# A change to a kernel

A Trainium2 kernel in Tile for eight cores. Each change is traced through the code before it is run; then its result is given, and at the end why.

## The inputs

From the reference program:

~~~python
D_MODEL = 2048
BATCH = 1
SEQ = 256
DEPTH = 1
CHUNK = 64
Q_BLOCK = 128
CONV_WIDTH = D_MODEL // 2
CONV_GROUPS = 8
CONV_K = 3
V_DIM = 128
N_HEADS = (D_MODEL - CONV_WIDTH) // V_DIM
QK_NOPE = 128
QK_ROPE = 64
Q_RANK = 768
KV_RANK = 512
ATTN_WIDTH = N_HEADS * V_DIM
MIX_WIDTH = CONV_WIDTH + ATTN_WIDTH
IN_WIDTH = 3 * CONV_WIDTH + Q_RANK + KV_RANK + QK_ROPE
D_FF = 4 * D_MODEL
ROPE_THETA = 10000.0
EPS = 1e-6
NEG_INF = -1e30
kernel_name = "hybrid_conv_mla_sandwich_block"
_drawn_inputs = setup_float32
def setup_float32(seed: int = 0) -> dict:
    key = jax.random.key(0)
    ks = jax.random.split(key, 17)
    def w(k, shape, fan_in):
        return jax.random.normal(k, shape, jnp.float32) * (fan_in ** -0.5)
    def gain(k, n):
        return 1.0 + 0.05 * jax.random.normal(k, (DEPTH, n), jnp.float32)
    return {
        "x": jax.random.normal(ks[0], (BATCH, SEQ, D_MODEL), jnp.float32),
        "pre_mix_g": gain(ks[1], D_MODEL),
        "w_in": w(ks[2], (DEPTH, D_MODEL, IN_WIDTH), D_MODEL),
        "conv_w": w(ks[3], (DEPTH, CONV_K, CONV_WIDTH), CONV_K),
        "q_norm_g": gain(ks[4], Q_RANK),
        "w_uq": w(ks[5], (DEPTH, Q_RANK, N_HEADS * (QK_NOPE + QK_ROPE)), Q_RANK),
        "kv_norm_g": gain(ks[6], KV_RANK),
        "w_ukv": w(ks[7], (DEPTH, KV_RANK, N_HEADS * (QK_NOPE + V_DIM)), KV_RANK),
        "conv_out_g": gain(ks[8], CONV_WIDTH),
        "attn_out_g": gain(ks[9], ATTN_WIDTH),
        "w_o": w(ks[10], (DEPTH, MIX_WIDTH, D_MODEL), MIX_WIDTH),
        "post_mix_g": gain(ks[11], D_MODEL),
        "pre_mlp_g": gain(ks[12], D_MODEL),
        "w_up": w(ks[13], (DEPTH, D_MODEL, D_FF), D_MODEL),
        "w_down": w(ks[14], (DEPTH, D_FF, D_MODEL), D_FF),
        "post_mlp_g": gain(ks[15], D_MODEL),
    }
def setup_float32(seed=0):
    import zlib
    import numpy as np
    out = dict(_drawn_inputs(seed))
    spreads = {}
    factors = {}
    for name, (base, spread) in spreads.items():
        noise = np.random.default_rng([zlib.crc32(name.encode()), seed]).standard_normal(out[name].shape)
        drawn = base * np.exp(spread * noise) if base else spread * noise
        out[name] = __import__('jax').numpy.asarray(drawn.astype(out[name].dtype))
    for name, factor in factors.items():
        out[name] = (out[name] * factor).astype(out[name].dtype)
    return out
def setup_inputs():
    return {k: jnp.asarray(v).astype(jnp.bfloat16) for k, v in setup_float32(0).items()}
~~~

## The kernel

This version passes the check below. Lines that stand in the diff are not repeated here, as marked.

~~~python
import contextlib
import math
import numpy as np
import ml_dtypes
import concourse.bass as bass
from concourse import mybir
BF = mybir.dt.bfloat16
F32 = mybir.dt.float32
ACTF = mybir.ActivationFunctionType
ALU = mybir.AluOpType
AX = mybir.AxisListType
ET = mybir.EngineType
ALL = ("core_a", "core_b", "hbm")
EPS = 1e-6
def input_shard_spec():
    return {
        "conv_w": (None, None, ALL),
        "w_uq": (None, None, ALL),
        "w_ukv": (None, None, ALL),
        "conv_out_g": (None, ALL),
        "attn_out_g": (None, ALL),
        "w_o": (None, None, ALL),
        "post_mix_g": (None, ALL),
        "w_up": (None, None, ALL),
        "w_down": (None, ALL, None),
    }
def _consts():
    lay = {}
    parts = {0: [], 1: []}
    pos = [0, 0]
    def put(g, name, arr):
        r, c = arr.shape
        a = np.zeros((128, c), np.float32)
        a[:r] = arr
        parts[g].append(a)
        lay[name] = (g, pos[g], pos[g] + c, r)
        pos[g] += c
    p = np.arange(256, dtype=np.float32)
    inv = np.power(np.float32(10000.0), -np.arange(0, 64, 2, dtype=np.float32) / np.float32(64.0)).astype(np.float32)
    ang = p[None, :] * inv[:, None]
    cos, sin = np.cos(ang), np.sin(ang)
    cos64 = np.concatenate([cos, cos], 0)
    sin64 = np.concatenate([-sin, sin], 0)
    dup = np.zeros((84, 128), np.float32)
    swp = np.zeros((84, 128), np.float32)
    for j in range(64):
        for h in (0, 64):
            dup[20 + j, h + j] = 1
            swp[20 + (j + 32) % 64, h + j] = 1
    put(0, "dup", dup)
    put(0, "swp", swp)
    put(0, "cosd", np.concatenate([cos64, cos64], 0))
    put(0, "sind", np.concatenate([sin64, sin64], 0))
    sw = np.zeros((128, 135), np.float32)
    for r in range(8):
        for t in range(16):
            sw[16 * r + t, 7 + 8 * t] = 1
    q = np.arange(128)
    put(1, "selw", sw)
    put(1, "sel2", (q[:, None] // 8 == q[None, :] // 8).astype(np.float32))
# ... lines 61 to 68 stand in the diff
        for j in range(2):
            for q in range(84):
# ... lines 71 to 83 stand in the diff
    G8 = [list(range(8))]
    def sync_dep(a, b):
        tc.add_manual_dep(a.ins, b.ins.name, mybir.DependencyInfo(mybir.DependencyClass.Sync, mybir.DependencyReason.DATA), reason="pace")
    with contextlib.ExitStack() as stack:
        sb = stack.enter_context(tc.sbuf_pool(name="sb", bufs=1))
        pp = stack.enter_context(tc.psum_pool(name="ps", bufs=1))
        early = contextlib.ExitStack()
        cur = [early.enter_context(tc.sbuf_pool(name="early", bufs=1))]
        def M(name, shape, dt=BF):
            return sb.tile(shape, dt, name=name)
        def S(name, shape, dt=BF, tag=None):
            return cur[0].tile(shape, dt, name=name, tag=tag or name)
# ... lines 96 to 102 stand in the diff
        yo = M("yo", [128, 8, 64])
        mr_ = [[M(f"mr{h}{j}", [128, 512]) for j in range(4)] for h in range(2)]
        og = M("og", [128, 2, 8, 256])
        recvs = [cg, sg, cvg, *atg, *yg, yo, *mr_[0], *mr_[1], og]
        stack.enter_context(tc.manual_schedule(engines={ET.PE, ET.DVE, ET.Activation, ET.Pool, ET.SP}))
        ident = M("ident", [128, 128])
        grow1 = S("grow1", [16, 128])
        nc.scalar.dma_start(out=grow1[:], in_=ins["pre_mix_g"][0, :].rearrange("(k p) -> k p", p=128))
        nc.scalar.dma_start(out=ident[:], in_=d_id[:, :])
        nc.scalar.preload_act_table_set("natural_log_exp_and_others")
        xs = [S(f"x{h}", [128, 2048]) for h in range(2)]
        for h in range(2):
            for q in range(2):
                nc.sync.dma_start(out=xs[h][:, q * 1024:(q + 1) * 1024], in_=x[0, h * 128:(h + 1) * 128, q * 1024:(q + 1) * 1024])
        pid = nc.sync.partition_id()
        pidv = nc.vector.partition_id()
        chain = []
        def ld(o, i, depth=4):
            d = nc.sync.dma_start(out=o, in_=i)
            if len(chain) >= depth:
                sync_dep(d, chain[-depth])
            chain.append(d)
            return d
        wc = S("wc", [128, 16, 256])
        for q in (3, 0, 1, 2):
# ... lines 128 to 145 stand in the diff
        ld(cb[1][:], d_cb[1][:, :])
        xo = M("xo", [128, 2, 256])
        for h in range(2):
            nc.sync.dma_start(out=xo[:, h, :], in_=x[0, bass.ds(pid * 16 + 128 * h, 16), :].rearrange("t (j f) -> (t j) f", j=8))
        gpr = M("gpr", [8, 256])
        nc.sync.dma_start(out=gpr[:], in_=ins["post_mlp_g"][0, :].rearrange("(j f) -> j f", j=8))
        wup = M("wup", [128, 16, 1024])
        for q in range(16):
            ld(wup[:, q:(q + 1), :], ins["w_up"][0, q * 128:(q + 1) * 128, :].rearrange("(k p) f -> p k f", p=128))
        wdn = M("wdn", [128, 8, 2048])
        for j in range(4):
            for q in range(4):
                ld(wdn[:, q * 2:(q + 1) * 2, j * 512:(j + 1) * 512], ins["w_down"][0, q * 256:(q + 1) * 256, j * 512:(j + 1) * 512].rearrange("(k p) f -> p k f", p=128))
        ones = M("ones", [128, 128])
        nc.gpsimd.memset(ones[:], 1.0)
        eps = M("eps", [128, 1], F32)
        nc.gpsimd.memset(eps[:], EPS)
        eps2 = M("eps2", [128, 1], F32)
        nc.gpsimd.memset(eps2[:], EPS * EPS)
        zero = M("zero", [128, 1], F32)
        nc.gpsimd.memset(zero[:], 0.0)
        lsc = M("lsc", [128, 1], F32)
        nc.gpsimd.memset(lsc[:], 0.5 * math.log(1.0 / 192.0))
        grow2 = S("grow2", [24, 128])
        nc.gpsimd.memset(grow2[:], 0.0)
        grq = S("grq", [1, 1344])
        nc.gpsimd.memset(grq[:, 1280:1344], 1.0)
        nc.gpsimd.dma_start(out=grq[:, 0:768], in_=ins["q_norm_g"][:, :])
        nc.gpsimd.dma_start(out=grq[:, 768:1280], in_=ins["kv_norm_g"][:, :])
        nc.gpsimd.dma_start(out=grow2[0:16, :], in_=ins["pre_mlp_g"][0, :].rearrange("(k p) -> k p", p=128))
        nc.gpsimd.dma_start(out=grow2[16:18, :], in_=ins["post_mix_g"][0, :].rearrange("(k p) -> k p", p=128))
        nc.gpsimd.dma_start(out=grow2[18:19, :], in_=ins["conv_out_g"][:, :])
        nc.gpsimd.dma_start(out=grow2[19:20, :], in_=ins["attn_out_g"][:, :])
        nc.gpsimd.dma_start(out=grow2[20:23, :], in_=ins["conv_w"][0, :, :])
        identf = M("identf", [128, 128], F32)
        nc.gpsimd.tensor_copy(identf[:], ident[:])
        idE = S("idE", [128, 128], F32)
        nc.gpsimd.tensor_scalar(idE[:], ident[:], EPS / 2048, None, ALU.mult)
        nc.gpsimd.memset(wkv[:, 0, :], 0.0)
        nc.gpsimd.memset(wkv[:, 6, :], 0.0)
        nc.gpsimd.memset(wq[:, 9, :], 0.0)
        nc.gpsimd.dma_start(out=wq[0:12, 9, 0:192], in_=ins["w_uq"][0, 756:768, :])
        nc.gpsimd.dma_start(out=wkv[12:84, 0, :], in_=ins["w_ukv"][0, 0:72, :])
        nc.gpsimd.dma_start(out=wkv[0:20, 6, :], in_=ins["w_ukv"][0, 492:512, :])
        mlr = M("mlr", [1, 384])
        nc.gpsimd.memset(mlr[:], 0.0)
        nc.gpsimd.memset(mlr[:, 0:64], 1.0)
        nc.gpsimd.memset(mlr[:, 320:384], -1e30)
        def C(name):
            g, a, b, r = lay[name]
            return cb[g][:r, a:b]
        cnt = [0]
        def rsqrt(o, i, scale, n=128, bias=None, p0=0):
            cnt[0] += 1
            t = S(f"lnt{cnt[0]}", [128, o.shape[-1]], F32, tag="lnt%d_%d" % (o.shape[-1], cnt[0] % 2))
            nc.scalar.activation(t[p0:p0 + n, :], i, ACTF.Ln, bias=eps[p0:p0 + n, :], scale=scale)
            if bias is None:
                nc.scalar.activation(o, t[p0:p0 + n, :], ACTF.Exp, scale=-0.5)
            else:
                nc.scalar.activation(o, t[p0:p0 + n, :], ACTF.Exp, scale=-0.5, bias=bias)
        cc = stack.enter_context(tc.collective(replica_groups=G8, shared_outs=[t[:] for t in recvs], sems=19))
        sems = list(cc.sems)
        def bc(dst, src, pat, kind="repeat"):
            s = sems.pop(0)
            inc = cc.remote_dma_broadcast_einops(dst, src, remote_sem=s, **{kind: pat})
            cc.wait_inc(s, inc, acquire=[dst])
        def warm(b, n, w=128):
            pw = P(b, [128, 128])
            for _ in range(n):
                nc.tensor.matmul(pw[:, 0:w], ones[:], ones[:, 0:w], start=True, stop=True)
        warm(6, 32)
        gps = P(7, [128, 16], BF)
        nc.tensor.transpose(gps[:], grow1[:], ident[0:16, 0:16])
        gA = M("gA", [128, 16], F32)
        nc.vector.tensor_copy(gA[:], gps[:])
# ... lines 221 to 227 stand in the diff
        gB = M("gB", [128, 24], F32)
        def tr(h, b):
            hs = slice(h * 128, (h + 1) * 128)
            for k in range(4):
                kt = 4 * b + k
                nc.tensor.transpose(tb[b][:, k, hs], xs[h][:, kt * 128:(kt + 1) * 128], ident[:])
            if b == 3 or (b == 0 and h == 1):
                for k in range(4):
                    kt = 4 * b + k
                    nc.scalar.activation(hT[:, kt, hs], tb[b][:, k, hs], ACTF.Copy, scale=gA[:, kt:kt + 1])
            else:
                nc.vector.tensor_tensor(hT[:, 4 * b:4 * b + 4, hs], tb[b][:, :, hs], gA[:, 4 * b:4 * b + 4].unsqueeze(2).broadcast_to([128, 4, 128]), ALU.mult)
        def sqx(h):
            nc.scalar.activation(junk[h], xs[h][:], ACTF.Square, accum_out=ssx[:, h:h + 1])
        for h in range(2):
# ... lines 243 to 248 stand in the diff
            for j in range(2):
                nc.tensor.matmul(gps2[0:84, j:j + 1], gq1[0:1, 84 * j:84 * j + 84], ones[0:1, 0:1], start=True, stop=True)
            gps3 = P(6, [128, 24], BF)
            nc.tensor.transpose(gps3[:], grow2[:], ident[0:24, 0:24])
            nc.vector.tensor_copy(gc[:], gps2[0:84, 0:2])
# ... lines 254 to 282 stand in the diff
            nc.tensor.matmul(Rp[:, h * 128:(h + 1) * 128], ssx[:, h:h + 1].broadcast_to([128, 128]), identf[:], start=True, stop=True)
        R = S("R", [128, 256], F32)
        rsqrt(R[:], Rp[:], 1.0 / 2048)
        prq = P(7, [128, 2, 256])
        for i in range(2):
            for h in range(2):
                nc.tensor.matmul(prq[:, i, h * 128:(h + 1) * 128], ssx[:, h:h + 1].broadcast_to([128, 128]), idE[:], start=(i == 0 and h == 0), stop=False, skip_group_check=True)
        ev = S("ev", [128, 2], F32)
        nc.vector.tensor_scalar(ev[:], ssx[:], EPS / 2048, EPS * EPS, ALU.mult, ALU.add)
        gg2 = M("gg2", [128, 2], F32)
        nc.vector.tensor_copy(gg2[:], gB[:, bass.ds(pidv * 2, 2)])
        nc.vector.tensor_mul(gg2[:], gg2[:], gB[:, 16:18])
        nc.gpsimd.tensor_copy(wq[:, :, 192:224], wq[:, :, 160:192])
        nc.gpsimd.tensor_copy(wq[:, :, 224:256], wq[:, :, 128:160])
        cosR = S("cosR", [128, 256], F32)
        sinR = S("sinR", [128, 256], F32)
        nc.gpsimd.tensor_mul(cosR[:], R[:], C("cosd"))
        nc.gpsimd.tensor_mul(sinR[:], R[:], C("sind"))
        csT = S("csT", [128, 256])
        nc.gpsimd.tensor_copy(csT[0:64, :], C("cosd")[0:64, :])
        nc.gpsimd.tensor_copy(csT[64:128, :], C("sind")[64:128, :])
        R2 = S("R2", [128, 256], F32)
        nc.gpsimd.tensor_mul(R2[:], R[:], R[:])
        cgt = cg[:].rearrange("p r j f -> p (r j) f")
# ... lines 307 to 329 stand in the diff
        nc.scalar.activation(Rkv[:], lnq[:, 1, :], ACTF.Exp, scale=-0.5)
        Rq = S("Rq", [128, 256], F32)
        nc.scalar.activation(Rq[:], lnq[:, 0, :], ACTF.Exp, scale=-0.5, bias=lsc[:])
        kr1 = S("kr1", [128, 256], F32)
        kr2 = S("kr2", [128, 256], F32)
        krT = S("krT", [128, 256])
# ... lines 336 to 364 stand in the diff
            psc[a] = P(3 if a == 0 else 7, [128, nk])
            nc.tensor.matmul(psc[a][:], mlr[:, 0:128], mlr[:, 384 - nk:384], start=True, stop=False)
            nc.tensor.matmul(psc[a][:], qrT[:, qs], krT[:, 0:nk], start=False, stop=False)
            nc.tensor.matmul(psc[a][:], qT[:, qs], kT[:, 0:nk], start=False, stop=True)
            nmx = S(f"nmx{a}", [128, 1], F32)
            nc.vector.reduce_max(nmx[:], psc[a][:], AX.X, negate=True)
# ... lines 371 to 378 stand in the diff
            nc.vector.reciprocal(ri[a][:], rs[a][:])
            pn[a] = S(f"pn{a}", [128, nk])
            nc.vector.tensor_scalar(pn[a][:], pe[a][:], ri[a][:], None, ALU.mult)
            ppt[a] = P(4 if a == 0 else 0, [128, nk], BF)
# ... lines 383 to 420 stand in the diff
        nc.scalar.activation(ycs[:], be[:], ACTF.Square)
        warm(3, 12)
        pcs = P(0, [128, 256])
        nc.tensor.matmul(pcs[:], ones[:], ycs[:], start=True, stop=True)
        rc = S("rc", [128, 256], F32, tag="cosR")
        rsqrt(rc[:], pcs[:], 1.0 / 128)
        cvs = S("cvs", [128, 256])
        nc.vector.scalar_tensor_tensor(cvs[:], be[:], gB[:, 18:19], rc[:], ALU.mult, ALU.mult)
        bc(cvg[:], cvs[:], "R p f -> S p R f")
        early.close()
        cur[0] = stack.enter_context(tc.sbuf_pool(name="late", bufs=1, reuse_waits="tile"))
        sel2 = M("sel2", [128, 128], F32)
        nc.gpsimd.tensor_copy(sel2[:], C("sel2"))
        py = [P(1 + h, [128, 2, 128]) for h in range(2)]
        def wo_mm(h, k0, k1):
            for k in range(k0, k1):
                rhs = cvg[:, k, h * 128:(h + 1) * 128] if k < 8 else atg[h][:, k - 8, :]
                for ft in range(2):
# ... lines 439 to 445 stand in the diff
            ysb = ys[h][:, 0:128].bitcast(BF)
            ysq = S(f"ysq{h}", [128, 2, 128])
            nc.scalar.activation(ysq[:], py[h][:], ACTF.Square)
            for ft in range(2):
                nc.vector.tensor_scalar(ysb[:, ft * 128:ft * 128 + 128], py[h][:, ft, :], gg2[:, ft:ft + 1], None, ALU.mult)
            if h == 0:
                wo_mm(1, 0, 5)
            pys = P(3 if h == 0 else 0, [128, 1])
            for ft in range(2):
                nc.tensor.matmul(pys[:], ysq[:, ft, :], ones[:, 0:1], start=(ft == 0), stop=(ft == 1))
            nc.vector.tensor_copy(ys[h][:, 128:129], pys[:])
            bc(yg[h][:], ys[h][:], "R p f -> S p R f")
            if h == 0:
                wo_mm(1, 5, 8)
        yos = S("yos", [128, 8, 2, 2, 16])
        for h in range(2):
            for ft in range(2):
                nc.scalar.activation(yos[:, :, h, ft, :], py[h][:, ft, :].rearrange("p (s t) -> p s t", s=8), ACTF.Copy, scale=gB[:, 16 + ft:17 + ft])
# ... lines 464 to 475 stand in the diff
            ygk = yg[h][:, :, 0:128].bitcast(BF).rearrange("p r (a f) -> p r a f", a=2)
            hv = hts[h][:, ks, :].rearrange("p (r a) f -> p r a f", a=2)
            nc.vector.tensor_tensor(hv, ygk[:, k0 // 2:k1 // 2, :, :], Rys[h][:].unsqueeze(1).unsqueeze(1).broadcast_to([128, n, 2, 128]), ALU.mult)
        def h2_add(h, k0, k1):
            ks = slice(k0, k1)
            nc.vector.tensor_tensor(hts[h][:, ks, :], hts[h][:, ks, :], xg2[:, ks, h * 128:(h + 1) * 128], ALU.add)
        pb = [[P(4 + 2 * h + g, [128, 4, 128]) for g in range(2)] for h in range(2)]
        def up_mm(h, k0, k1):
            for k in range(k0, k1):
                for m in range(8):
                    nc.tensor.matmul(pb[h][m // 4][:, m % 4, :], wup[:, k, m * 128:(m + 1) * 128], hts[h][:, k, :], start=(k == 0 and m % 4 == 0), stop=(k == 15), skip_group_check=True)
        def act_fn(h):
            a = S(f"act{h}", [128, 8, 128])
            rl = S(f"rl{h}", [128, 8, 128])
            for g in range(2):
                gs = slice(4 * g, 4 * g + 4)
# ... lines 492 to 513 stand in the diff
            rj = S(f"rj{h}", [128, 16])
            nc.vector.scalar_tensor_tensor(rj[:], Rys[h][:, bass.ds(pidv * 16, 16)], 1.0, C("e16"), ALU.mult, ALU.mult, accum_out=ryo[:, h:h + 1])
        yv = yo[:].rearrange("p j (h a t) -> p j h a t", h=2, a=2)
        yp = S("yp", [128, 2, 2, 16, 8])
        for h in range(2):
            for b in range(2):
                nc.gpsimd.tensor_copy(yp[:, h, b, :, :], yv[:, :, h, b, :].rearrange("p j t -> p t j"))
        pz = P(3, [128, 2, 2, 128])
        for h in range(2):
            for b in range(2):
                nc.tensor.matmul(pz[:, h, b, :], yp[:, h, b, :, :].rearrange("p t j -> p (t j)"), ident[:], start=True, stop=True)
        pgp = P(2, [128, 256])
        nc.tensor.matmul(pgp[:], C("e8"), gpr[:], start=True, stop=True)
        acts = [act_fn(0), None]
        z = S("z", [128, 2, 256], F32)
        zj = S("zj", [128, 2, 256])
        zs = S("zs", [128, 2], F32)
        for h in range(2):
            nc.vector.scalar_tensor_tensor(z[:, h, :], pz[:, h, :, :].rearrange("p b f -> p (b f)"), ryo[:, h:h + 1], xo[:, h, :], ALU.mult, ALU.add)
# ... lines 533 to 539 stand in the diff
        nc.vector.tensor_scalar(rz1[:], pzs[:], 1.0 / 2048, EPS, ALU.mult, ALU.add)
        rz2 = S("rz2", [128, 2], F32)
        nc.vector.reciprocal(rz2[:], rz1[:])
        lz2 = S("lz2", [128, 2], F32)
        nc.scalar.activation(lz2[:], rz2[:], ACTF.Ln)
# ... lines 545 to 551 stand in the diff
            c0, c1_ = cols
            pd = P(j % 4 if bank is None else bank, [128, c1_ - c0])
            for m in range(8):
                nc.tensor.matmul(pd[:], acts[h][:, m, :], wdn[:, m, j * 512 + c0:j * 512 + c1_], start=(m == 0), stop=(m == 7))
            ms = S(f"ms{h}{j}{c0}", [128, c1_ - c0])
            if j % 2:
                nc.scalar.copy(ms[:], pd[:])
            else:
                nc.vector.tensor_copy(ms[:], pd[:])
            bc(mr_[h][j][:, c0:c1_], ms[:], "R (S t) f -> S (R t) f", kind="rearrange")
        pm = [P(4, [128, 256]), P(5, [128, 256])]
        def fsum(h, j8):
            o = selw0 + 7 - j8
            nc.tensor.matmul(pm[h][:], cb[1][:, o:o + 128], mr_[h][j8 // 2][:, (j8 % 2) * 256:(j8 % 2) * 256 + 256], start=(j8 == 0), stop=(j8 == 7))
        fin = {}
        def final_a(h):
            mj = S(f"mj{h}", [128, 256])
            mss = S(f"mss{h}", [128, 1], F32)
            nc.scalar.activation(mj[:], pm[h][:], ACTF.Square, accum_out=mss[:])
            pmg = S(f"pmg{h}", [128, 256], F32)
            nc.vector.tensor_mul(pmg[:], pm[h][:], gpost[:])
            fin[h] = (mss, pmg)
        def final_b(h):
            mss, pmg = fin[h]
            pms = P(6 + h, [128, 1])
            nc.tensor.matmul(pms[:], sel2[:], mss[:], start=True, stop=True)
            lm = S(f"lm{h}", [128, 1], F32)
            nc.scalar.activation(lm[:], pms[:], ACTF.Ln, bias=eps[:], scale=rz4[:, h:h + 1])
            rf = S(f"rf{h}", [128, 1], F32)
            nc.scalar.activation(rf[:], lm[:], ACTF.Exp, scale=-0.5, bias=lz2[:, h:h + 1])
            oo = S(f"oo{h}", [128, 256])
            nc.vector.scalar_tensor_tensor(oo[:], pmg[:], rf[:], z[:, h, :], ALU.mult, ALU.add)
            bc(og[:, h, :, :], oo[:], "R p f -> S p R f")
            nc.sync.dma_start(
                out=out[0, h * 128:(h + 1) * 128, :].rearrange("(r t) (j f) -> (t j) r f", t=16, j=8),
                in_=og[:, h, :, :])
        for j in range(4):
            down(0, j)
        down(1, 0)
        for j8 in range(6):
            fsum(0, j8)
        down(1, 1)
        for j8 in range(6, 8):
            fsum(0, j8)
        final_a(0)
        down(1, 2)
        final_b(0)
        down(1, 3, (0, 256), bank=3)
        down(1, 3, (256, 512), bank=0)
        for j8 in range(8):
            fsum(1, j8)
        final_a(1)
        final_b(1)
~~~

## The check

Each version is built for the chip and then run in the instruction-level simulator with its race detector on. The run must end, and the outputs must be finite and agree with the reference within bounds. A version can fail by a data race, a semaphore race, a deadlock, NaN or inf, wrong values, a read of memory that it has not written, or a refusal by the build. The simulator fills memory that was never written with NaN and refuses most reads of bytes that still belong to an earlier tile. Tile gives a tile its slot at its first write; tiles of one tag take their slots in the order in which the code first writes them, while other ready work may be reordered; a deadlock over slots is found when the kernel is built.

## Change 1, to the kernel above

~~~diff
--- before.py
+++ after.py
@@ -61,8 +61,9 @@
     put(1, "e8", (np.arange(8)[:, None] == q[None, :] % 8).astype(np.float32))
     put(1, "e16", (q[:, None] // 8 == np.arange(16)[None, :]).astype(np.float32))
     f = np.zeros((16, 256), np.float32)
-    f[0:16:2, 0:128] = 1.0 / 768
-    f[1:16:2, 128:256] = 1.0 / 512
+    f[0:16:2, 0:128] = 1.0
+    f[1:16:2, 128:256] = 1.0
+    sc = np.zeros((8, 84, 2), np.float32)
     cbs = [np.concatenate(parts[g], 1).astype(ml_dtypes.bfloat16) for g in range(2)]
     mk = np.zeros((8, 84, 4), np.float32)
     for c in range(8):
@@ -71,13 +72,15 @@
                 g = 168 * c + 84 * j + q
                 mk[c, q, 2 * j + 0] = g < 768
                 mk[c, q, 2 * j + 1] = 768 <= g < 1280
-    return cbs, lay, f, mk.astype(ml_dtypes.bfloat16)
+                sc[c, q, j] = 768 ** -0.5 if g < 768 else 512 ** -0.5
+    return cbs, lay, f.astype(ml_dtypes.bfloat16), sc, mk.astype(ml_dtypes.bfloat16)
 def kernel(tc, ins, outs):
     nc = tc.nc
-    cb_np, lay, f_np, mk_np = _consts()
+    cb_np, lay, f_np, sc_np, mk_np = _consts()
     d_id = nc.inline_tensor(np.eye(128, dtype=np.float32).astype(ml_dtypes.bfloat16), name="c_ident")
     d_cb = [nc.inline_tensor(cb_np[g], name=f"c_bf{g}") for g in range(2)]
     d_sqk = nc.inline_tensor(f_np, name="c_sqk")
+    d_sc = nc.inline_tensor(sc_np, name="c_sc")
     d_mk = nc.inline_tensor(mk_np, name="c_mk")
     out = outs[0]
     x = ins["x"]
@@ -96,7 +99,7 @@
         def P(b, shape, dt=F32):
             return pp.tile(shape, dt, name=f"bk{b}", tag=f"bk{b}")
         cg = M("cg", [84, 8, 2, 256])
-        sg = M("sg", [16, 256], F32)
+        sg = M("sg", [16, 512])
         cvg = M("cvg", [128, 8, 256])
         atg = [M(f"atg{h}", [128, 8, 128]) for h in range(2)]
         yg = [M(f"yg{h}", [128, 8, 129], F32) for h in range(2)]
@@ -128,18 +131,25 @@
             nc.sync.dma_start(out=wc[:, q * 4:(q + 1) * 4, :], in_=ins["w_in"][0, q * 512:(q + 1) * 512, bass.ds(pid * 168 + 2984, 256)].rearrange("(k p) f -> p k f", p=128))
         mk = S("mk", [84, 4])
         nc.sync.dma_start(out=mk[:], in_=d_mk[bass.ds(pid, 1), :, :].rearrange("o p f -> (o p) f"))
+        sqs = S("sqs", [84, 2], F32)
+        nc.sync.dma_start(out=sqs[:], in_=d_sc[bass.ds(pid, 1), :, :].rearrange("o p f -> (o p) f"))
         wq = S("wq", [84, 10, 256])
         wkv = S("wkv", [84, 7, 256])
-        ld(wq[:, 0:9, 0:192], ins["w_uq"][0, 0:756, :].rearrange("(k p) f -> p k f", p=84))
+        wv = S("wv", [128, 16, 3, 128])
+        def ld_wv(j, q):
+            return ld(wv[:, q * 4:(q + 1) * 4, j, :], ins["w_in"][0, q * 512:(q + 1) * 512, bass.ds(pid * 128 + 1024 * j, 128)].rearrange("(k p) f -> p k f", p=128))
+        for q in range(3):
+            ld_wv(2, q)
         ld(wkv[:, 1:6, :], ins["w_ukv"][0, 72:492, :].rearrange("(k p) f -> p k f", p=84))
         cb = [M(f"cb{g}", [128, cb_np[g].shape[1]]) for g in range(2)]
         ld(cb[0][:], d_cb[0][:, :])
-        sqk = M("sqk", [16, 256], F32)
+        sqk = M("sqk", [16, 256])
         nc.sync.dma_start(out=sqk[:], in_=d_sqk[:, :])
-        wv = S("wv", [128, 16, 3, 128])
-        for j in (2, 0, 1):
+        ld(wq[:, 0:9, 0:192], ins["w_uq"][0, 0:756, :].rearrange("(k p) f -> p k f", p=84))
+        gated = ld_wv(2, 3)
+        for j in (0, 1):
             for q in range(4):
-                ld(wv[:, q * 4:(q + 1) * 4, j, :], ins["w_in"][0, q * 512:(q + 1) * 512, bass.ds(pid * 128 + 1024 * j, 128)].rearrange("(k p) f -> p k f", p=128))
+                ld_wv(j, q)
         wo = M("wo", [128, 16, 256])
         for q in range(4):
             ld(wo[:, q * 4:(q + 1) * 4, :], ins["w_o"][0, q * 512:(q + 1) * 512, :].rearrange("(k p) f -> p k f", p=128))
@@ -221,7 +231,7 @@
         ssx = S("ssx", [128, 2], F32)
         hT = S("hT", [128, 16, 256])
         xg2 = M("xg2", [128, 16, 256])
-        junk = [xg2[:, 8 * h:8 * h + 8, :].rearrange("p a b -> p (a b)") for h in range(2)]
+        junk = [wdn[:, h, :] for h in range(2)]
         tb = [P(b, [128, 4, 256], BF) for b in range(4)]
         gq1 = S("gq1", [1, 168])
         gc = S("gc", [84, 2], F32)
@@ -243,6 +253,8 @@
             for b in (3, 0, 1, 2):
                 tr(h, b)
         sqx(0)
+        def xg2_evac(b):
+            nc.vector.tensor_tensor(xg2[:, 4 * b:4 * b + 4, :], tb[b][:], gB[:, 4 * b:4 * b + 4].unsqueeze(2).broadcast_to([128, 4, 256]), ALU.mult)
         def gain_cols():
             nc.vector.tensor_copy(gq1[:], grq[:, bass.ds(pidv * 168, 168)])
             gps2 = P(7, [128, 32], F32)
@@ -254,29 +266,34 @@
             nc.vector.tensor_copy(gB[:], gps3[:])
         pc = [P(4 + j, [84, 256]) for j in range(2)]
         for k in list(range(12, 16)) + list(range(0, 12)):
-            if k == 8:
+            if k == 0:
                 gain_cols()
+                xg2_evac(3)
+                xg2_evac(0)
             for j in range(2):
                 nc.tensor.matmul(pc[j][:], wc[:, k, 88 + 84 * j:172 + 84 * j], hT[:, k, :], start=(k == 12), stop=(k == 11))
         cs = S("cs", [84, 2, 256])
         csq = S("csq", [84, 2, 256])
         nc.vector.tensor_scalar(cs[:, 0, :], pc[0][:], gc[:, 0:1], None, ALU.mult)
-        nc.scalar.activation(cs[:, 1, :], pc[1][:], ACTF.Copy, scale=gc[:, 1:2])
+        sync_dep(gated, nc.scalar.activation(cs[:, 1, :], pc[1][:], ACTF.Copy, scale=gc[:, 1:2]))
         bc(cg[:].rearrange("p r j f -> p r (j f)"), cs[:].rearrange("p j f -> p (j f)"), "R p f -> S p R f")
         for j in range(2):
-            nc.scalar.activation(csq[:, j, :], pc[j][:], ACTF.Square)
+            nc.scalar.activation(csq[:, j, :], pc[j][:], ACTF.Square, scale=sqs[:, j:j + 1])
         sqx(1)
-        warm(7, 10)
+        pu = {2: P(6, [128, 256])}
+        def conv_mm(j, k0, k1):
+            for k in range(k0, k1):
+                nc.tensor.matmul(pu[j][:], wv[:, k, j, :], hT[:, k, :], start=(k == 0), stop=(k == 15))
+        conv_mm(2, 0, 4)
         pss = P(4, [2, 256])
         for j in range(2):
             nc.tensor.matmul(pss[:], mk[:, 2 * j:2 * j + 2], csq[:, j, :], start=(j == 0), stop=(j == 1))
-        ssl = S("ssl", [2, 256], F32)
-        nc.vector.tensor_copy(ssl[:], pss[:])
-        bc(sg[:], ssl[:], "R p f -> S (R p) f")
-        warm(7, 30)
-        def xg2_evac(b):
-            nc.vector.tensor_tensor(xg2[:, 4 * b:4 * b + 4, :], tb[b][:], gB[:, 4 * b:4 * b + 4].unsqueeze(2).broadcast_to([128, 4, 256]), ALU.mult)
-        for b in (3, 0, 1):
+        ssl = S("ssl", [2, 2, 256])
+        nc.vector.tensor_copy(ssl[:, 0, :], pss[:])
+        nc.vector.tensor_sub(ssl[:, 1, :], pss[:], ssl[:, 0, :])
+        bc(sg[:], ssl[:].rearrange("p a f -> p (a f)"), "R p f -> S (R p) f")
+        conv_mm(2, 4, 12)
+        for b in (1, 2):
             xg2_evac(b)
         Rp = P(5, [128, 256])
         for h in range(2):
@@ -307,23 +324,26 @@
         pkr = P(3, [128, 2, 256])
         nc.tensor.matmul(pkr[:, 0, :], C("dup"), cgt[:, 15, :], start=True, stop=True)
         nc.tensor.matmul(pkr[:, 1, :], C("swp"), cgt[:, 15, :], start=True, stop=True)
-        pkv = P(4, [128, 512])
+        pk = P(4, [128, 256])
         for t in range(7):
-            nc.tensor.matmul(pkv[:, 0:256], wkv[:, t, 0:128], cgt[:, 9 + t, :], start=(t == 0), stop=(t == 6))
-        pq = P(5, [128, 2, 256])
+            nc.tensor.matmul(pk[:], wkv[:, t, 0:128], cgt[:, 9 + t, :], start=(t == 0), stop=(t == 6))
+        pq = [P(1, [128, 256]), P(5, [128, 256])]
         def q_mm(m):
             for t in range(10):
-                nc.tensor.matmul(pq[:, m, :], wq[:, t, m * 128:(m + 1) * 128], cgt[:, t, :], start=(t == 0), stop=(t == 9))
+                nc.tensor.matmul(pq[m][:], wq[:, t, m * 128:(m + 1) * 128], cgt[:, t, :], start=(t == 0), stop=(t == 9))
+        for i in range(2):
+            for a in range(2):
+                nc.tensor.matmul(prq[:, i, :], sqk[:, i * 128:(i + 1) * 128], sg[:, a * 256:(a + 1) * 256], start=False, stop=(a == 1), skip_group_check=True)
         q_mm(1)
-        nc.tensor.matmul(prq[:, 0, :], sqk[:, 0:128], sg[:], start=False, stop=True, skip_group_check=True)
-        nc.tensor.matmul(prq[:, 1, :], sqk[:, 128:256], sg[:], start=False, stop=True, skip_group_check=True)
+        q_mm(0)
         pvr = P(0, [128, 2])
         for tt in range(2):
-            nc.tensor.matmul(pvr[:, tt:tt + 1], sg[:, tt * 128:(tt + 1) * 128], sqk[:, 128:129], start=True, stop=True)
-        q_mm(0)
+            for a in range(2):
+                nc.tensor.matmul(pvr[:, tt:tt + 1], sg[:, a * 256 + tt * 128:a * 256 + (tt + 1) * 128], sqk[:, 128:129], start=(a == 0), stop=(a == 1))
+        pv = P(2, [128, 2, 128])
         for tt in range(2):
             for t in range(7):
-                nc.tensor.matmul(pkv[:, 256 + tt * 128:384 + tt * 128], cgt[:, 9 + t, tt * 128:(tt + 1) * 128], wkv[:, t, 128:256], start=(t == 0), stop=(t == 6))
+                nc.tensor.matmul(pv[:, tt, :], cgt[:, 9 + t, tt * 128:(tt + 1) * 128], wkv[:, t, 128:256], start=(t == 0), stop=(t == 6))
         lnq = S("lnq", [128, 2, 256], F32)
         nc.scalar.activation(lnq[:], prq[:], ACTF.Ln, bias=eps2[:])
         Rkv = S("Rkv", [128, 256], F32)
@@ -336,29 +356,24 @@
         nc.vector.tensor_mul(kr1[:], pkr[:, 0, :], cosR[:])
         nc.vector.tensor_mul(kr2[:], pkr[:, 1, :], sinR[:])
         nc.vector.tensor_add(krT[:], kr1[:], kr2[:])
-        xg2_evac(2)
         qrc = S("qrc", [128, 256], F32)
-        nc.vector.tensor_mul(qrc[:], pq[:, 1, :], csT[:])
+        nc.vector.tensor_mul(qrc[:], pq[1][:], csT[:])
         lnv = S("lnv", [128, 2], F32)
         nc.vector.tensor_add(lnv[:], pvr[:], ev[:])
         rv = S("rv", [128, 2], F32)
         nc.scalar.activation(lnv[:], lnv[:], ACTF.Ln)
         nc.scalar.activation(rv[:], lnv[:], ACTF.Exp, scale=-0.5)
         kT = S("kT", [128, 256])
-        nc.vector.tensor_mul(kT[:], pkv[:, 0:256], Rkv[:])
+        nc.vector.tensor_mul(kT[:], pk[:], Rkv[:])
         qrT = S("qrT", [128, 256])
         nc.vector.tensor_mul(qrT[:], qrc[:], Rq[:])
         qT = S("qT", [128, 256])
-        nc.vector.tensor_mul(qT[:], pq[:, 0, :], Rq[:])
+        nc.vector.tensor_mul(qT[:], pq[0][:], Rq[:])
         vt = S("vt", [128, 2, 128])
         for tt in range(2):
-            nc.scalar.activation(vt[:, tt, :], pkv[:, 256 + tt * 128:384 + tt * 128], ACTF.Copy, scale=rv[:, tt:tt + 1])
-        pu = {2: P(6, [128, 256]), 0: P(1, [128, 256]), 1: P(2, [128, 256])}
-        def conv_mm(j, k0, k1):
-            for k in range(k0, k1):
-                nc.tensor.matmul(pu[j][:], wv[:, k, j, :], hT[:, k, :], start=(k == 0), stop=(k == 15))
+            nc.scalar.activation(vt[:, tt, :], pv[:, tt, :], ACTF.Copy, scale=rv[:, tt:tt + 1])
         psc, pe, rs, ri, pn, ppt, pT, po, osq, ats = ([None, None] for _ in range(10))
-        conv_mm(2, 0, 12)
+        conv_mm(2, 12, 16)
         for a in range(2):
             nk = 128 * (a + 1)
             qs = slice(a * 128, (a + 1) * 128)
@@ -371,8 +386,8 @@
             pe[a] = S(f"pe{a}", [128, nk])
             rs[a] = S(f"rs{a}", [128, 1], F32)
             nc.scalar.activation(pe[a][:], psc[a][:], ACTF.Exp, bias=nmx[:], accum_out=rs[a][:])
-        conv_mm(2, 12, 16)
-        conv_mm(0, 0, 6)
+        pu[0] = P(1, [128, 256])
+        conv_mm(0, 0, 8)
         for a in range(2):
             nk = 128 * (a + 1)
             ri[a] = S(f"ri{a}", [128, 1], F32)
@@ -383,38 +398,46 @@
             for kt in range(a + 1):
                 nc.tensor.transpose(ppt[a][:, kt * 128:(kt + 1) * 128], pn[a][:, kt * 128:(kt + 1) * 128], ident[:])
             if a == 0:
-                conv_mm(0, 6, 9)
+                conv_mm(0, 8, 11)
+        ce = S("ce", [128, 256], F32, tag="kr1")
         for a in range(2):
             nk = 128 * (a + 1)
+            if a == 1:
+                nc.vector.tensor_mul(ce[:], pu[2][:], R2[:])
             pT[a] = S(f"pT{a}", [128, nk])
             nc.vector.tensor_copy(pT[a][:], ppt[a][:])
-        conv_mm(0, 9, 12)
+        conv_mm(0, 11, 14)
         for a in range(2):
             po[a] = P(5 if a == 0 else 3, [128, 128])
             for kt in range(a + 1):
                 nc.tensor.matmul(po[a][:], vt[:, kt, :], pT[a][:, kt * 128:(kt + 1) * 128], start=(kt == 0), stop=(kt == a))
             osq[a] = S(f"osq{a}", [128, 128])
             nc.scalar.activation(osq[a][:], po[a][:], ACTF.Square)
-        conv_mm(0, 12, 16)
-        ce = S("ce", [128, 256], F32, tag="kr1")
-        nc.vector.tensor_mul(ce[:], pu[2][:], R2[:])
+        conv_mm(0, 14, 16)
+        pu[1] = P(2, [128, 256])
+        conv_mm(1, 0, 4)
         cu = S("cu", [128, 258], F32)
         nc.gpsimd.memset(cu[:, 0:2], 0.0)
+        nc.vector.tensor_mul(cu[:, 2:258], pu[0][:], ce[:])
+        c1 = S("c1", [128, 256], F32, tag="qrc")
+        ro = [None, None]
         for a in range(2):
             pos_ = P(7 if a == 0 else 4, [128, 128])
             nc.tensor.matmul(pos_[:], ones[:], osq[a][:], start=True, stop=True)
-            ro = S(f"ro{a}", [128, 128], F32)
-            rsqrt(ro[:], pos_[:], 1.0 / 128)
+            ro[a] = S(f"ro{a}", [128, 128], F32)
+            rsqrt(ro[a][:], pos_[:], 1.0 / 128)
+            if a == 0:
+                nc.scalar.activation(c1[:], cu[:, 2:258], ACTF.Copy, scale=gB[:, 22:23])
+        conv_mm(1, 4, 16)
+        be = S("be", [128, 256], F32, tag="kr2")
+        def send_at(a):
             ats[a] = S(f"ats{a}", [128, 128])
-            nc.vector.scalar_tensor_tensor(ats[a][:], po[a][:], gB[:, 19:20], ro[:], ALU.mult, ALU.mult)
+            nc.vector.scalar_tensor_tensor(ats[a][:], po[a][:], gB[:, 19:20], ro[a][:], ALU.mult, ALU.mult)
             bc(atg[a][:], ats[a][:], "R p f -> S p R f")
-        conv_mm(1, 0, 16)
-        nc.vector.tensor_mul(cu[:, 2:258], pu[0][:], ce[:])
-        c1 = S("c1", [128, 256], F32, tag="qrc")
-        nc.scalar.activation(c1[:], cu[:, 2:258], ACTF.Copy, scale=gB[:, 22:23])
+        send_at(0)
         nc.vector.scalar_tensor_tensor(c1[:], cu[:, 1:257], gB[:, 21:22], c1[:], ALU.mult, ALU.add)
+        send_at(1)
         nc.vector.scalar_tensor_tensor(c1[:], cu[:, 0:256], gB[:, 20:21], c1[:], ALU.mult, ALU.add)
-        be = S("be", [128, 256], F32, tag="kr2")
         nc.vector.tensor_mul(be[:], c1[:], R[:])
         nc.vector.tensor_mul(be[:], pu[1][:], be[:])
         ycs = S("ycs", [128, 256])
@@ -439,7 +462,7 @@
                     nc.tensor.matmul(py[h][:, ft, :], wo[:, k, ft * 128:(ft + 1) * 128], rhs, start=(k == 8 and ft == 0), stop=(k == 7), skip_group_check=True)
         for h in range(2):
             wo_mm(h, 8, 16)
-        warm(3, 30)
+        warm(3, 16)
         wo_mm(0, 0, 8)
         ys = [S(f"ys{h}", [128, 129], F32) for h in range(2)]
         for h in range(2):
@@ -464,12 +487,6 @@
         bc(yo[:], yos[:].rearrange("p s h a t -> p s (h a t)"), "R p S f -> S p R f", kind="rearrange")
         hts = [S(f"h2_{h}", [128, 16, 128]) for h in range(2)]
         Rys = [S(f"Ry{h}", [128, 128]) for h in range(2)]
-        def h2_norm(h):
-            st = S(f"st{h}", [128, 1], F32)
-            nc.vector.reduce_sum(st[:], yg[h][:, :, 128:129].rearrange("p r o -> p (r o)"), AX.X)
-            pry = P(0 if h == 0 else 3, [128, 128])
-            nc.tensor.matmul(pry[:], st[:].broadcast_to([128, 128]), identf[:], start=True, stop=True)
-            rsqrt(Rys[h][:], pry[:], 1.0 / 2048)
         def h2_mul(h, k0, k1):
             ks = slice(k0, k1)
             n = (k1 - k0) // 2
@@ -492,22 +509,35 @@
                 nc.scalar.activation(rl[:, gs, :], pb[h][g][:], ACTF.Relu)
                 nc.vector.tensor_mul(a[:, gs, :], rl[:, gs, :], rl[:, gs, :])
             return a
-        def h2_all(h):
-            pts = [0, 2, 6, 10, 16]
-            for i in range(5):
-                if i < 4:
-                    h2_mul(h, pts[i], pts[i + 1])
-                if i > 0:
-                    h2_add(h, pts[i - 1], pts[i])
-        warm(3, 50)
-        h2_norm(0)
-        h2_all(0)
-        up_mm(0, 0, 2)
-        h2_norm(1)
-        h2_all(1)
-        up_mm(0, 2, 6)
-        for k in range(6, 16):
-            up_mm(1, k - 6, k - 5)
+        warm(3, 30)
+        def h2_st(h):
+            st = S(f"st{h}", [128, 1], F32)
+            nc.vector.reduce_sum(st[:], yg[h][:, :, 128:129].rearrange("p r o -> p (r o)"), AX.X)
+            pry = P(0 if h == 0 else 3, [128, 128])
+            nc.tensor.matmul(pry[:], st[:].broadcast_to([128, 128]), identf[:], start=True, stop=True)
+            rsqrt(Rys[h][:], pry[:], 1.0 / 2048)
+        h2_st(0)
+        h2_mul(0, 0, 2)
+        h2_mul(0, 2, 6)
+        h2_add(0, 0, 2)
+        h2_mul(0, 6, 10)
+        h2_add(0, 2, 6)
+        up_mm(0, 0, 4)
+        h2_st(1)
+        h2_mul(0, 10, 16)
+        h2_add(0, 6, 10)
+        h2_mul(1, 0, 2)
+        h2_add(0, 10, 16)
+        h2_mul(1, 2, 6)
+        h2_add(1, 0, 2)
+        h2_mul(1, 6, 10)
+        h2_add(1, 2, 6)
+        h2_mul(1, 10, 16)
+        h2_add(1, 6, 10)
+        h2_add(1, 10, 16)
+        up_mm(0, 4, 8)
+        for k in range(8, 16):
+            up_mm(1, k - 8, k - 7)
             up_mm(0, k, k + 1)
         ryo = S("ryo", [128, 2], F32)
         for h in range(2):
@@ -533,7 +563,7 @@
             nc.scalar.activation(zj[:, h, :], z[:, h, :], ACTF.Square, accum_out=zs[:, h:h + 1])
         gpost = S("gpost", [128, 256])
         nc.scalar.copy(gpost[:], pgp[:])
-        up_mm(1, 10, 13)
+        up_mm(1, 8, 12)
         pzs = P(3, [128, 2])
         nc.tensor.matmul(pzs[:], sel2[:], zs[:], start=True, stop=True)
         rz1 = S("rz1", [128, 2], F32)
@@ -545,7 +575,7 @@
         rz4 = S("rz4", [128, 2], F32)
         nc.vector.tensor_mul(rz4[:], rz2[:], rz2[:])
         nc.vector.tensor_scalar(rz4[:], rz4[:], 1.0 / 2048, None, ALU.mult)
-        up_mm(1, 13, 16)
+        up_mm(1, 12, 16)
         acts[1] = act_fn(1)
         selw0 = lay["selw"][1]
         def down(h, j, cols=(0, 512), bank=None):
~~~

### Trace

1. Hunks in order.
 - `_consts`: `f` becomes 0/1 in bf16; new `sc` [8,84,2] holds 768^-0.5 or 512^-0.5.
 - `kernel`: `d_sc` is added.
 - `sg` goes from [16,256] F32 to [16,512] bf16, the same 1024 bytes per partition.
 - Loads: `sqs` is new, `sqk` becomes bf16, the `wq` load moves later, and the `wv` loads are split around it. `gated = ld_wv(2, 3)` names one load.
 - `junk` moves from `xg2` to `wdn[:, h, :]`.
 - `xg2_evac` is defined earlier; blocks 3 and 0 run at k == 0, 1 and 2 later.
 - `sync_dep(gated, ...cs[:, 1, :]...)` is added; `csq` gets a scale; `warm` calls give way to `conv_mm(2, ...)`; `ssl` becomes a bf16 high/low pair.
 - Banks: `pk` 4, `pq` 1 and 5, `pv` 2, `pu[2]` 6, `pu[0]` 1, `pu[1]` 2.
 - The attention and conv tail is reordered; `ro` becomes a list; `send_at` is added.
 - The h2 phase is interleaved; `up_mm` split points change.

2. Scaling of the norm sums. Before: sum of squares times 1/768 in `f`. Now `Square` with `scale=sqs[:, j:j+1]` gives (c/sqrt(768))², and `f` is 1. `sqs` is [84,2] F32, filled by its DMA from row `pid`, and g = 168c + 84j + q matches the `mk` index. Each scalar column is [84,1] for an 84-partition operand. The values are the same sums, so this place is sound.

3. The high/low pair. `ssl[:, 0, :]` is bf16 of `pss`, and `ssl[:, 1, :]` is `pss` minus that. The subtraction has one PSUM input and one SBUF input, which is legal. The broadcast payload is 2 rows of 512, and eight ranks give 16 rows of `sg`. Readers take `sg[:, a*256:(a+1)*256]` for a = 0, 1 and the `pvr` slices a*256 + tt*128, ending at 512. Both matmul operands are now bf16. The `prq` writes from `sqk` and `sg` use `start=False` onto columns that the four `ssx`/`idE` matmuls have all written since the bank's one `start=True` (i == 0, h == 0), so they accumulate.

4. PSUM reuse.
 - Bank 1: `tb[1]` is read by `xg2_evac(1)`, then `pq[0]` is written, read by `qT`, then `pu[0]`.
 - Bank 2: `tb[2]` is read by `xg2_evac(2)` before `pv`; `pv` is read by the two `vt` copies before `pu[1]`.
 - Bank 3: `tb[3]` is read by `xg2_evac(3)` before `pkr`.
 - Bank 6: `gps3` is copied to `gB` before `pu[2]`.
 Each last read stands in the code before the next tile's first write, and `xg2_evac(3)` follows `gain_cols()`, which writes `gB`. These close.

5. Direction of the new manual dependency. `sync_dep(a, b)` calls `add_manual_dep(a.ins, b.ins.name, ...)`. In `ld`, `sync_dep(d, chain[-depth])` makes the new load d wait for an older one, so the first argument waits. Hence `gated`, the load of `wv[:, 12:16, 2, :]`, waits for the ScalarE copy into `cs[:, 1, :]`. Could that alone stop anything? The copy needs `pc[1]`, `gc` and `wc`. `wc` is loaded by SP before `gated`, and `gc` comes from `grq`, loaded on the GpSimd queue. `conv_mm(2, 12, 16)` reads the gated block only after the scores' inputs. By itself the pacing edge can be met.

6. What stands behind `gated` on SP. `manual_schedule` lists `ET.SP`, so SP keeps the written order: `gated`, 8 `wv` loads, 4 `wo` loads, `cb[1]`, the `xo` and `gpr` loads, 16 `wup` loads, then 16 `wdn` loads. Does the depth-4 chain tie the `wdn` loads to `gated`? The first `wdn` load is 8+4+1+16+1 = 30 loads after it, remainder 2 modulo 4, and the q = 0 loads for j = 0..3 sit at 30, 34, 38 and 42, all remainder 2. So the chain edges of these q = 0 loads do not reach `gated`. The queue does: the Trainium skill's DMA page states that DMA engines do not wait on semaphores and that any wait is made by the issuing sequencer before dispatch. While SP waits for `gated`, no later load, `wdn` included, is issued.

7. The new `junk`. `junk = [wdn[:, h, :] for h in range(2)]`, and `sqx(h)` writes `junk[h]` as the [128,2048] bf16 output of `Square`. Shape and engine are legal. Who else writes those bytes? `ld(wdn[:, q*2:(q+1)*2, j*512:(j+1)*512], ...)` with q = 0 and j = 0..3 writes `wdn[:, 0:2, :]` completely. Those four loads stand in the code before `sqx(0)`. The dependency tracker therefore sees a write after a write: the `Square` must wait for the four loads. The old `junk` lay in `xg2`, whose first real write comes later in the code, so that hazard ran the other way.

8. Following `sqx(0)` on ScalarE. `sqx(0)` is written right after the `tr` loop, ahead of the `pc` matmul loop. The `cs[:, 1, :]` copy is written after that loop. `ET.Activation` is also under `manual_schedule`, and the skill's PSUM page gives ScalarE's queue as strict FIFO, so the copy cannot run until `sqx(0)` has passed its wait. The chain of waits is:
 - `sqx(0)` waits for the q = 0 `wdn` loads;
 - those loads sit on SP behind `gated`;
 - `gated` waits for the `cs[:, 1, :]` copy;
 - that copy sits on ScalarE behind `sqx(0)`.
 This is a closed cycle with no data-dependent branch and no escape by timing.

9. Could the cycle be broken by the `wdn` loads reaching another queue? `ld` uses `nc.sync.dma_start` only, and neither `wdn` nor `sqx` is rewritten elsewhere in the printed diff. Were the wait somehow met, a second fault would follow: `Square` of `xs[0]` and `xs[1]` would land over w_down blocks k = 0 and 1 after they had loaded, and `down` reads `wdn[:, m, ...]` for m = 0..7, giving wrong values. That is met later than the cycle.

10. Remaining places.
 - `ce` (tag kr1), `c1` (tag qrc) and `be` (tag kr2) are first written after the last reads of `kr1`, `qrc` and `kr2`.
 - `cu[:, 0:2]` is zeroed before `cu[:, 1:257]` is read.
 - `ro[a]` is filled for both a before `send_at`.
 - `up_mm(0)` covers 0-4, 4-8, 8-16; `up_mm(1)` covers 0-8, 8-12, 12-16.
 - In the h2 order every `h2_add` range follows its `h2_mul` range.
 Nothing more is found there.

11. Weighing. The overwrite of `wdn` would give wrong values, but the run has to get past `sqx(0)` first. The ScalarE/SP cycle in step 8 holds on every schedule that keeps the written queue orders, and it is met early, before the first broadcast. The forecast is a deadlock, found either when the kernel is built or when the simulator stops.

Verdict before the run: it deadlocks (chance of passing: 3 in 100).

### Result

The version deadlocked.

~~~text
concourse.bass_interp.DeadlockException: Deadlock detected!
Core 0, ins I-159, InstDMACopy from kernel.py::124 deadlocked waiting for instruction I-395, InstActivation from kernel.py::278 to complete in instruction I-159
Core 0, ins I-160, InstDMACopy from kernel.py::124 deadlocked waiting for instruction I-159, InstDMACopy from kernel.py::124 to start in instruction I-160
Core 0, ins I-161, InstDMACopy from kernel.py::124 deadlocked waiting for instruction I-160, InstDMACopy from kernel.py::124 to start in instruction I-161
Core 0, ins I-165, InstDMACopy from kernel.py::124 deadlocked waiting for instruction I-164, InstDMACopy from concourse/ker
~~~

## Trying a fix

Step 8 found this cycle. I-159 is `gated`; I-395, line 278, is the `cs[:, 1, :]` copy. I-160 and I-161 are loads queued behind I-159; the message is cut within I-165's line. `junk` can move to bytes that no load fills: `xg2[:, 4:12, :]` is evacuated only after `sqx(1)`.

~~~diff
--- before.py
+++ after.py
@@ -232,5 +232,5 @@
         hT = S("hT", [128, 16, 256])
         xg2 = M("xg2", [128, 16, 256])
-        junk = [wdn[:, h, :] for h in range(2)]
+        junk = [xg2[:, 4:12, :].rearrange("p a b -> p (a b)") for h in range(2)]
         tb = [P(b, [128, 4, 256], BF) for b in range(4)]
         gq1 = S("gq1", [1, 168])
~~~

`sqx(0)` no longer waits for a load behind `gated`, and w_down stays intact. The scratch holds 8 times 256, or 2048, elements and adds no space. `xg2_evac(3)` and `xg2_evac(0)` write blocks outside 4:12; `xg2_evac(1)` and `xg2_evac(2)` overwrite the scratch after both squares. Sharing it adds an ordered ScalarE write after write. A hidden fault in the reordered tail remains the main risk, though the printed bank and tag orders close. Chance of passing: 88 in 100.

The patched version passed the check.

The run confirms that moving `junk` off `wdn` ends the deadlock, and that the values agree although both Squares share one scratch; the patched version was not run on a chip. The patch cures the fault. It gives up the scratch in `wdn` and makes `xg2_evac(1)` and `xg2_evac(2)` wait for the Squares. A scratch tile of its own would avoid that sharing, but at 4,096 bytes a partition it does not fit beside the printed tiles of `sb` and `early` in about 208 KiB.

## Why change 1 failed

The deciding rule comes from the code: overlapping accesses to one tile, at least one of them a write, are ordered as written, and each engine listed in `manual_schedule` keeps its written order. The Trainium skill's PSUM page also gives ScalarE a strict FIFO queue. Before the change `junk` lay in `xg2`, which no load fills, so its output added no wait for a load on SP; `sqx(0)` waited there only for the loads of its input `xs[0]`, which stand early in SP's order.

On a chip. The build stops while the instructions are being ordered, so no program exists and nothing reaches a chip.

The trace in hindsight. Step 8 decided it, resting on step 6 (SP's order) and step 7 (the overlap with `wdn`). The load counts of step 6 hold, so only the queue ties the four q = 0 `wdn` loads to `gated`. The result settles the direction of the manual dependency in step 5.

The second fault of step 9, Square written over loaded `wdn` blocks, was never reached by a run. The patched version does not have it, since its Squares write nothing to `wdn`.

To carry over. When scratch output moves into a tile that a DMA also fills, check which write stands first in the code, and trace the DMA's issuing queue for any load made to wait on an instruction behind that scratch write.
